# A change to a kernel

A Trainium2 kernel in raw Bass. Each change is traced through the code before it is run; then its result is given, and at the end why.

## The inputs

From the reference program:

~~~python
D_MODEL = 1024
BATCH = 1
SEQ = 256
DEPTH = 2
HEAD_DIM = 64
EPS = 1e-6
A_HEADS = 8
A_PATTERNS = ((128, 1), (512, 4), (2048, 16))
B_Q_HEADS = 8
B_KV_HEADS = 2
B_GROUP = B_Q_HEADS // B_KV_HEADS
B_WINDOW = 128
ATTN_BLOCK = 128
ROPE_THETA = 500000.0
ROT_DIM = HEAD_DIM // 4
C_HEADS = 8
C_KEY_DIM = D_MODEL // C_HEADS
C_VAL_DIM = D_MODEL // C_HEADS
C_CHUNK = 64
D_FF = (7 * D_MODEL) // 2
N_EXPERTS = 8
TOP_K = 2
MOE_BLOCK = 128
N_EVEN = (DEPTH + 1) // 2
N_ODD = DEPTH // 2
A_WIDTH = A_HEADS * HEAD_DIM
B_Q_WIDTH = B_Q_HEADS * HEAD_DIM
B_KV_WIDTH = B_KV_HEADS * HEAD_DIM
IN_ATTN = 3 * A_WIDTH + B_Q_WIDTH + 2 * B_KV_WIDTH
MIX_ATTN = A_WIDTH + B_Q_WIDTH
C_K_WIDTH = C_HEADS * C_KEY_DIM
C_V_WIDTH = C_HEADS * C_VAL_DIM
IN_REC = 2 * C_K_WIDTH + 2 * C_V_WIDTH
kernel_name = "hybrid_dilated_swa_hgrn2_moe"
~~~

The reference program's inputs, by name, type and shape:

~~~text
x: float32 [1, 256, 1024]
positions: int32 [1, 256]
g_mix: float32 [2, 1024]
g_ffn: float32 [2, 1024]
g_final: float32 [1024]
w_in_attn: float32 [1, 1024, 2304]
w_out_attn: float32 [1, 1024, 1024]
attn_sinks: float32 [1, 8]
w_in_rec: float32 [1, 1024, 4096]
rec_lower_bounds: float32 [2, 1024]
rec_norm_g: float32 [1, 1024]
w_out_rec: float32 [1, 1024, 1024]
w_gate_dense: float32 [1, 1024, 3584]
w_up_dense: float32 [1, 1024, 3584]
w_down_dense: float32 [1, 3584, 1024]
w_router: float32 [1, 1024, 8]
w_gate_moe: float32 [1, 8, 1024, 3584]
w_up_moe: float32 [1, 8, 1024, 3584]
w_down_moe: float32 [1, 8, 3584, 1024]
~~~

## The kernel

This version passes the check below. Parts that the changes do not touch are left out, as marked.

~~~python
from contextlib import ExitStack
import numpy as np
import concourse.bass as bass
from concourse import mybir
ALU = mybir.AluOpType
ACT = mybir.ActivationFunctionType
AX = mybir.AxisListType
F32 = mybir.dt.float32
F32R = mybir.dt.float32r
I32 = mybir.dt.int32
U32 = mybir.dt.uint32
U8 = mybir.dt.uint8
P = 128
TT = 2
TOK = P * TT
D = 1024
KC = D // P
EPS = 1e-6
HD = 64
AH, BH, KVH = 8, 8, 2
WIN_A, WIN_B = 128, 127
ROT = 16
THETA = 500000.0
CH = 8
FF = 3584
NE = 8
CAP = 128
UNIT = 2048
BLK = 512
RAW = 7
SPL = 3
FB = FF // BLK
FCH = FF // P
FFN_UNITS = 4 * FB + FCH // 2
LEAD = RAW + SPL
AHEAD = 3
LEVELS = 7
BIG = 3.0e38
SCALE = HD ** -0.5
GATE, UP, TR, YB = 0, 2, 4, 6
TB = (4, 5, 2, 3)
OWN = (2, 3, 4, 7)
OB = (5, 6, 4, 7)
SB, PB, VB = (0, 1), 2, (4, 5)
QKT = (0, 1, 2, 3, 6, 7, 3)
OUT_A = ((3, 6), (7, 0))
FILLER = {0: (6, 0, 0, 4), 1: (6, 1, 0, 4), 2: (7, 0, 0, 4), 3: (7, 1, 0, 4), 4: (8, 0, 0, 4), 5: (8, 1, 0, 4),
          8: (9, 0, 0, 2), 9: (9, 1, 0, 2), 11: (9, 0, 2, 4), 12: (9, 1, 2, 4),
          13: (10, 0, 0, 2), 14: (10, 0, 2, 4), 16: (10, 1, 0, 2), 17: (10, 1, 2, 4)}
SPLIT_AT = {2: 10, 4: 11, 8: 12, 13: 13}
LAST = ((TR, TR + 1), (GATE, UP))
OUT_R = ((0, 1), (6, 7))
class Tally:
    def __init__(self):
        self.count, self.per, self.var = {}, {}, None
    def at(self, key, less=0):
        c = self.count.get(key, 0) - less
        p = self.per.get(key, 0)
        return c if self.var is None or not p else self.var * p + c
    def step(self, key, by=1):
        self.count[key] = self.count.get(key, 0) + by
        return self.at(key)
    def enter(self, var, per):
        self.var, self.per, self.start = var, per, dict(self.count)
    def leave(self, rounds):
        for k in set(self.count) | set(self.per):
            got = self.count.get(k, 0) - self.start.get(k, 0)
            assert got == self.per.get(k, 0), (k, got, self.per.get(k, 0))
        self.count, self.var = dict(self.start), rounds
def spread(ap, dim, n):
    shape = list(ap.shape)
    assert shape[dim] == 1
    shape[dim] = n
    return ap.broadcast_to(shape)
def col_blocks(w, c0, n):
    v = w.rearrange("(k p) f -> p k f", p=P)
    return [v[:, h * 4:h * 4 + 4, c0:c0 + n] for h in range(2)]
def build(nc, x, positions, g_mix, g_ffn, g_final, w_in_attn, w_out_attn, attn_sinks, w_in_rec,
# ... lines 79 to 81 left out
    with ctx:
        def sb(name, shape, dt=F32):
            return ctx.enter_context(nc.sbuf_tensor(name, shape, dt))
        def sem(name):
            return ctx.enter_context(nc.semaphore(name))
# ... lines 87 to 89 left out
        X = sb("X", [P, TT, D])
        U = sb("U", [P, TT, D])
        t_hi = sb("t_hi", [P, KC, TOK], F32R)
        t_lo = sb("t_lo", [P, KC, TOK], F32R)
# ... lines 94 to 102 left out
        col = sb("col", [P, 56])
# ... lines 104 to 111 left out
        epsc = sb("epsc", [P, 4])
# ... lines 113 to 115 left out
        ST = sb("ST", [P, TOK], F32R)
# ... lines 117 to 130 left out
        bank = [ctx.enter_context(nc.psum_tensor(f"bank{i}", [P, BLK], F32)) for i in range(8)]
        def w_at(a, n):
            return work[:, a:a + n]
        NH = 2 * AH + BH + 2 * KVH + AH
# ... lines 135 to 149 left out
        V = w_at(11264, 2048).rearrange("p (t n) -> p t n", t=TT)
# ... lines 151 to 153 left out
        H = w_at(0, TT * FF).rearrange("p (t f) -> p t f", t=TT)
# ... lines 155 to 158 left out
        S = w_at(8704, TOK).rearrange("p (t c) -> p t c", t=TT)
        SL = w_at(8960, TOK).rearrange("p (t c) -> p t c", t=TT)
# ... lines 161 to 163 left out
        sent = nc.dram_tensor("sent", [(2 * NE + 1) * CAP, D], F32).ap()
        done = nc.dram_tensor("done", [2 * NE * CAP, D], F32).ap()
        outb = w_at(0, TT * D).rearrange("p (t n) -> p t n", t=TT)
        def outputs_at(t_part, h_part, j):
            return t_part[:, j, :] if j >= AH // 2 else h_part[:, j // 2, j % 2 * TOK:(j % 2 + 1) * TOK]
        def proj_place(nb, t, src):
            first = (0, AH, 28, 2 * AH, 2 * AH + BH)[nb]
            if nb == 3:
                return (proj[:, t, first:first + 8, :].rearrange("p (j a) d -> p a j d", a=2),
                        src[:].rearrange("p (a j d) -> p a j d", a=2, j=4))
            h = 4 if nb == 4 else 8
            return proj[:, t, first:first + h, :], src[:, 0:h * HD].rearrange("p (h d) -> p h d", h=h)
# ... lines 176 to 184 left out
        free = [sem(f"free{i}") for i in range(8)]
# ... lines 186 to 192 left out
        th_done = sem("th_done")
# ... lines 194 to 242 left out
        FILLS = {GATE: 4, GATE + 1: 3 + 1, UP: 4, UP + 1: 3 + 1, TR: 4, TR + 1: 3, YB: 1, YB + 1: 1}
        FULLS = {GATE + 1: 1, UP + 1: 1, TR: 4, TR + 1: 3}
        ROUND = dict([(f"fill{b}", c) for b, c in FILLS.items()] + [(f"full{b}", c) for b, c in FULLS.items()],
                     unit=FFN_UNITS)
        def level_bank(i, hf):
            return 4 + (1 + 2 * i + hf) % 4
        Y_FREED = (13, 14)
        ZEROED = 2 * NE - 1 + NE + 1
# ... lines 251 to 257 left out
            def load(src, k):
                seen = n.step("unit")
                if k >= RAW:
                    sp.wait_ge(lo_done, n.at("unit", RAW))
                shape = src.shape
                dst = raw[:, k % RAW, :]
                if len(shape) == 4:
                    dst = dst.rearrange("p (e k n) -> p e k n", e=1, k=shape[2])
                else:
                    dst = dst.rearrange("p (k n) -> p k n", k=shape[1])
                sp.dma_start(dst, src).then_inc(loaded[k % RAW], 16)
# ... lines 269 to 273 left out
            def expert_unit(u, e):
                if u >= 4 * FB:
                    return dv[:, bass.ds(e, 1), u - 4 * FB]
                b, h = u // 4, u % 2
                return (gv, uv)[u % 4 // 2][:, bass.ds(e, 1), 4 * h:4 * h + 4, b * BLK:(b + 1) * BLK]
# ... lines 279 to 298 left out
        def _(pool):
            pool.memset(ident[:], 0.0).then_inc(pool_seq, 1)
            pool.memset(tri[:], 1.0).then_inc(pool_seq, 1)
            pool.memset(ones[:], 1.0).then_inc(consts, 1)
            pool.memset(epsc[:, 0:1], EPS).then_inc(consts, 1)
            pool.memset(epsc[:, 1:2], float(np.pi / 2)).then_inc(consts, 1)
            pool.wait_ge(pool_seq, 2)
            pool.affine_select(out=ident[:], in_=ident[:], compare_op=ALU.not_equal, fill=1.0, base=0,
# ... lines 307 to 322 left out
            for r in range(1, 2 * NE):
                pool.dma_start(sent[r * CAP:(r + 1) * CAP, :], zeros).then_inc(zeroed, 16)
            for r in range(NE - 1, 2 * NE):
                pool.dma_start(done[r * CAP:(r + 1) * CAP, :], zeros).then_inc(zeroed, 16)
            pool.wait_ge(zeroed, 16 * ZEROED)
            pool.dma_start(sent[2 * NE * CAP:, :], zeros).then_inc(y_stored, 16)
            for hf in range(2):
                pool.wait_ge(fg_done, 4 * (hf + 1))
# ... lines 331 to 354 left out
            seq = [2]
            def link(ins):
                ins.then_inc(pool_seq, 1)
                seq[0] += 1
                pool.wait_ge(pool_seq, seq[0])
# ... lines 360 to 418 left out
        def _(act):
            n = Tally()
            def link(ins):
                ins.then_inc(act_seq, 1)
                act.wait_ge(act_seq, n.step("seq"))
            def wait_full(b):
                n.step(f"fill{b}")
                act.wait_ge(full[b], n.step(f"full{b}"))
            def wait_units(k, *banks):
                saw_product(*banks)
                act.wait_ge(unit_done, unit_at(k))
            def unit_at(k):
                return k if n.var is None else n.var * FFN_UNITS + k
            def saw_product(*banks):
                for b in banks:
                    n.step(f"fill{b}")
            def drained(*banks):
                for b in banks:
                    act.wait_ge(free[b], n.at(f"fill{b}"))
            def saw(*banks):
                for b in banks:
                    n.step(f"fill{b}")
                    n.step(f"full{b}")
            def split_to(k):
                while n.count.get("u", 0) < k:
                    u = n.count["u"] = n.count.get("u", 0) + 1
                    n.step("unit")
                    r = (u - 1) % RAW
                    act.wait_ge(loaded[r], n.step(f"loaded{r}", 16))
                    if u > SPL:
                        act.wait_ge(unit_done, n.at("unit", SPL))
                    for half, signal in ((slice(0, UNIT // 2), hi_half), (slice(UNIT // 2, UNIT), hi_done)):
                        act.activation(w_hi[:, (u - 1) % SPL, half], raw[:, r, half], ACT.Copy).then_inc(signal, 1)
            act.dma_start(rows[0:16, :], g_mix.rearrange("l (k p) -> (l k) p", p=P)).then_inc(gain_in, 16)
            act.dma_start(rows[16:32, :], g_ffn.rearrange("l (k p) -> (l k) p", p=P)).then_inc(small_in, 16)
# ... lines 454 to 460 left out
            def rms(k):
                for t in range(TT):
                    link(act.activation(U[:, t, :], X[:, t, :], ACT.Square, accum_out=ss[:, k, t:t + 1]))
                act.activation(ss[:, k, 2:4], ss[:, k, 0:2], ACT.Sqrt, scale=1.0 / D,
                               bias=epsc[:, 0:1]).then_inc(sq_done, 1)
            def t_hi_part(gain, first=None, parts=range(4)):
                for j in parts:
                    if j == 2 and first is not None:
                        split_to(first + 1)
                    wait_full(TB[j])
                    for c in range(2):
                        k = 2 * j + c
                        act.activation(t_hi[:, k, :], bank[TB[j]][:, c * TOK:(c + 1) * TOK], ACT.Copy,
                                       scale=col[:, gain + k:gain + k + 1]).then_inc(th_done, 1)
            saw(6, 7)
            act.wait_ge(consts, 12)
# ... lines 477 to 486 left out
            act.activation(rope[:, 6, :, :], rope[:, 4, :, :], ACT.Sin, scale=-1.0,
                           bias=epsc[:, 1:2]).then_inc(rope_s, 1)
            act.wait_ge(wr_in, 16)
            act.activation(wr_hi, wr[:], ACT.Copy).then_inc(wr_hi_d, 1)
            def place(nb, b):
                to, src = proj_place(nb, 0, bank[b])
                act.activation(to, src, ACT.Copy, scale=ss[:, 0, 4:5]).then_inc(free[b], 1)
            def qk_copy(j):
                c = min(2, 13 - 2 * j)
                act.activation(qkT[:, 2 * j:2 * j + c, :],
                               bank[QKT[j]][:, 0:c * TOK].rearrange("p (c n) -> p c n", c=c),
                               ACT.Copy).then_inc(free[QKT[j]], 1)
            for nb in range(2):
                split_to(nb + 2 + SPL)
# ... lines 501 to 514 left out
            for s in range(AH + BH + 3):
# ... lines 516 to 519 left out
                if s - 3 >= 0 and (s - 3) % 2 == 1:
                    j = (s - 3) // 2
                    saw_product(VB[j % 2])
                    act.wait_ge(pv_done, 2 * j + 2)
                    act.activation(outputs_at(t_hi, h_hi, j), bank[VB[j % 2]][:, 0:TOK], ACT.Copy).then_inc(oh_done, 1)
                if 0 <= s - 2 < AH + BH:
                    h = s - 2
                    wait_full(PB)
                    if h >= 2:
                        act.wait_ge(pv_done, h - 1)
                    act.activation(pT[:, h % 2, :], bank[PB][:, 0:3 * P], ACT.Copy).then_inc(free[PB], 1)
                if s < AH + BH:
                    k, g = s % 3, s >= AH
# ... lines 533 to 538 left out
                    if g:
                        act.activation(att[:, k, 8:10], att[:, k, 10:12], ACT.Exp,
                                       scale=SCALE).then_inc(ex_ready, 1)
                if s == 4:
                    saw_product(7)
                    wait_units(8, 6)
                    place(3, 6)
                if s == 6:
                    wait_units(9, 3)
                    for t in range(TT):
                        to, src = proj_place(4, t, bank[3][:, t * 256:(t + 1) * 256])
                        ins = act.activation(to, src, ACT.Copy, scale=ss[:, 0, 4 + t:5 + t])
                    ins.then_inc(free[3], 1)
                if s == AH - 1:
                    wait_full(QKT[6])
                    qk_copy(6)
                if s in SPLIT_AT:
                    split_to(SPLIT_AT[s])
            def out_proj(base, banks):
                split_to(base + 4)
                saw_product(*banks[0], *banks[1])
            def next_stage(k, gain, base, x_banks):
                split_to(base + 2)
                t_hi_part(gain, parts=(0, 1))
                if k < 3:
                    split_to(base + SPL)
                t_hi_part(gain, parts=(2, 3))
                drained(*x_banks)
                rms(k)
                act.wait_ge(rs_done, k + 1)
            out_proj(9, OUT_A)
            next_stage(1, 16, 13, OUT_A[0] + OUT_A[1])
            def ffn_dense(base):
                for b in range(FB):
                    split_to(base + 4 * b + 5)
                    wait_units(base + 4 * b + 2, GATE, GATE + 1)
                    for t in range(TT):
                        act.activation(H[:, t, b * BLK:(b + 1) * BLK], bank[GATE + t][:], ACT.Silu,
                                       scale=ss[:, 1, 4 + t:5 + t]).then_inc(free[GATE + t], 1)
                    saw_product(UP, UP + 1)
                    if b == FB - 1:
                        for g in range(2):
                            hidden_hi(g)
                for g in range(2, 14):
                    split_to(base + 28 + g - 2 + 1 + SPL)
# ... lines 584 to 586 left out
            def hidden_hi(g):
                wait_full(TR + g % 2)
                act.activation(h_hi[:, g % 2, :], bank[TR + g % 2][:], ACT.Copy).then_inc(hh_done, 1)
            ffn_dense(13)
            next_stage(2, 8, 55, (YB, YB + 1, GATE, GATE + 1))
# ... lines 592 to 608 left out
            def evict(nb):
                saw_product(2 * nb % 4, 2 * nb % 4 + 1)
                act.wait_ge(unit_done, 63 + 2 * nb + 2)
                cs = slice(nb % 2 * BLK, (nb % 2 + 1) * BLK)
                for t in range(TT):
                    act.activation((V if nb < 2 else U)[:, t, cs], bank[2 * nb % 4 + t][:],
                                   ACT.Copy if nb < 2 else ACT.Silu,
                                   scale=ss[:, 2, 4 + t:5 + t]).then_inc(free[2 * nb % 4 + t], 1)
            def squares(t):
                for f4 in (2 * t, 2 * t + 1):
                    wait_full(OB[f4])
                    act.activation(sq[:, f4, :], bank[OB[f4]][:], ACT.Square).then_inc(osq_done, 1)
# ... lines 621 to 630 left out
            act.wait_ge(oss_done, 4)
            act.activation(ss16[:, 1], ss16[:, 0], ACT.Sqrt, scale=1.0 / P, bias=epsc[:, 0:1]).then_inc(ostd_done, 1)
            evict(2)
            split_to(70 + SPL)
            t_hi_part(32, parts=(0, 1))
            evict(3)
            split_to(72 + SPL)
            t_hi_part(32, parts=(2, 3))
            out_proj(71, OUT_R)
            next_stage(3, 24, U0, OUT_R[0] + OUT_R[1])
            saw(0, 1)
            split_to(U0 + AHEAD)
            act.dma_start(gf[:], g_final.rearrange("(o n) -> o n", o=1).broadcast_to([P, D])).then_inc(gf_in, 16)
            saw(4, 5)
            act.wait_ge(rt_d, 1)
            act.activation(rt[:, 5, :, 0:1], rt[:, 4, :, 0:1], ACT.Exp).then_inc(rt_e, 1)
            def gather_hi():
                for m, b in enumerate((GATE + 1, UP + 1)):
                    wait_full(b)
                    for c in range(4):
                        k = 4 * m + c
                        act.activation(t_hi[:, k, 0:CAP], bank[b][:, c * P:(c + 1) * P], ACT.Copy,
                                       scale=col[:, 24 + k:25 + k]).then_inc(th_done, 1)
            gather_hi()
            act.wait_ge(rounds_in, 1)
            assert (n.count[f"fill{YB}"], n.count[f"fill{YB + 1}"]) == Y_FREED
            before = act.value_load(nrounds[0:1, 1:2], min_val=NE - 1, max_val=2 * NE - 1)
            def expert(last):
                act.activation(epsc[:, 2:3], epsc[:, 0:1], ACT.Silu)
                for b in range(FB):
                    split_to(U0 + 4 * b + 5)
                    wait_units(U0 + 4 * b + 2, GATE + b % 2)
                    act.activation(H[:, 0, b * BLK:(b + 1) * BLK], bank[GATE + b % 2][:],
                                   ACT.Silu).then_inc(free[GATE + b % 2], 1)
                    saw_product(UP + b % 2)
                    if last and b == 3:
                        wait_full(TR)
                        act.activation(ST[:], bank[TR][:, 0:TOK], ACT.Copy).then_inc(free[TR], 1)
                for g in range(2):
                    hidden_hi(g)
                split_to(U0 + 28 + SPL)
                if not last:
                    gather_hi()
                for g in range(2, 7):
                    split_to(U0 + 28 + 2 * (g - 2) + 2 + SPL)
                    hidden_hi(g)
                split_to(U0 + FFN_UNITS + (0 if last else AHEAD))
            with act.Fori(0, before) as i:
# ... lines 679 to 681 left out
                wait_units(U0 + FFN_UNITS, YB, YB + 1)
                act.activation(ybuf[:, 0:BLK], bank[YB][:], ACT.Copy).then_inc(free[YB], 1)
                n.count["u"] = U0 + AHEAD
                n.leave(before)
            expert(True)
            act.activation(epsc[:, 2:3], epsc[:, 0:1], ACT.Sqrt)
            act.wait_ge(y_half, 1)
            act.activation(y_hi[0], bank[YB][:].rearrange("p (c n) -> p c n", c=4), ACT.Copy).then_inc(yh_done, 1)
            act.wait_ge(unit_done, unit_at(U0 + FFN_UNITS))
            act.activation(y_hi[1], bank[YB + 1][:].rearrange("p (c n) -> p c n", c=4), ACT.Copy).then_inc(yh_done, 1)
            saw_product(YB, YB + 1)
            def part_square(t, m):
                saw(LAST[t][m])
                drained(LAST[t][m])
                ms = slice(m * BLK, (m + 1) * BLK)
                act.activation(U[:, t, ms], X[:, t, ms], ACT.Square,
                               accum_out=ss[:, 4, 2 * m + t:2 * m + t + 1]).then_inc(part_sq, 1)
# ... lines 699 to 707 left out
        def _(dve):
            n = Tally()
            def link(ins):
                ins.then_inc(dve_seq, 1)
                dve.wait_ge(dve_seq, n.step("seq"))
            def wait_full(b):
                n.step(f"fill{b}")
                dve.wait_ge(full[b], n.step(f"full{b}"))
            def wait_units(k, *banks):
                saw_product(*banks)
                dve.wait_ge(unit_done, unit_at(k))
            def unit_at(k):
                return k if n.var is None else n.var * FFN_UNITS + k
            def saw_product(*banks):
                for b in banks:
                    n.step(f"fill{b}")
            def drained(*banks):
                for b in banks:
                    dve.wait_ge(free[b], n.at(f"fill{b}"))
            def saw(*banks):
                for b in banks:
                    n.step(f"fill{b}")
                    n.step(f"full{b}")
            def split_to(k):
                while n.count.get("u", 0) < k:
                    u = n.count["u"] = n.count.get("u", 0) + 1
                    n.step("unit")
                    s, r = (u - 1) % SPL, (u - 1) % RAW
                    for half, ready, signal in ((slice(0, UNIT // 2), hi_half, lo_half),
                                                (slice(UNIT // 2, UNIT), hi_done, lo_done)):
                        dve.wait_ge(ready, n.at("unit"))
                        dve.tensor_tensor(w_lo[:, s, half], raw[:, r, half], w_hi[:, s, half].bitcast(F32),
                                          ALU.subtract).then_inc(signal, 1)
            def inverse_rms(k):
                dve.wait_ge(sq_done, k + 1)
                dve.reciprocal(ss[:, k, 4:6], ss[:, k, 2:4]).then_inc(rs_done, 1)
                dve.wait_ge(rs_done, k + 1)
            def t_lo_part(gain, first=None, parts=range(4)):
                for j in parts:
                    if j == 2 and first is not None:
                        split_to(first + 1)
                    wait_full(TB[j])
                    dve.wait_ge(th_done, n.step("th", 2))
                    for c in range(2):
                        k = 2 * j + c
# ... lines 753 to 755 left out
                        if c == 1:
                            ins.then_inc(free[TB[j]], 1)
            dve.wait_ge(consts, 12)
            dist = mi[:, 0, :]
# ... lines 760 to 766 left out
            dve.wait_ge(full[6], 1)
            dve.tensor_copy(col[:, 0:16], bank[6][:, 0:16]).then_inc(free[6], 1)
            dve.wait_ge(free[6], 1)
            t_lo_part(0, first=0)
            dve.wait_ge(full[7], 1)
            dve.tensor_copy(col[:, 16:56], bank[7][:, 16:56]).then_inc(free[7], 1)
            dve.wait_ge(free[7], 1)
            split_to(SPL)
# ... lines 775 to 794 left out
            link(dve.tensor_tensor(lbc[:, 1, :], col[:, 40:48], lbc[:, 0, :], ALU.subtract))
            dve.tensor_tensor(lbc[:, 2, :], col[:, 48:56], lbc[:, 0, :], ALU.subtract).then_inc(lb_d, 1)
            dve.wait_ge(pos_in, 16 * TT)
            link(dve.tensor_copy(posf[:], posi[:]))
# ... lines 799 to 826 left out
            dve.wait_ge(wr_hi_d, 1)
            dve.tensor_tensor(wr_lo, wr[:], wr_hi.bitcast(F32), ALU.subtract).then_inc(wr_split, 1)
            def place(nb, b):
                to, src = proj_place(nb, 1, bank[b])
                dve.tensor_scalar(to, src, ss[:, 0, 5:6], None, ALU.mult).then_inc(free[b], 1)
            def rotate(h0, h1, steps):
                x1, x2 = proj[:, :, h0:h1, 0:8], proj[:, :, h0:h1, 8:16]
                sin = spread(rope[:, 5].rearrange("p t (o d) -> p t o d", o=1), 2, h1 - h0)
                cos = spread(rope[:, 6].rearrange("p t (o d) -> p t o d", o=1), 2, h1 - h0)
                r = [rp[:, i, :, h0:h1, :] for i in range(4)]
                dve.tensor_tensor(r[0], x1, cos, ALU.mult).then_inc(rope_m, 1)
                dve.tensor_tensor(r[1], x2, sin, ALU.mult).then_inc(rope_m, 1)
                dve.tensor_tensor(r[2], x2, cos, ALU.mult).then_inc(rope_m, 1)
                dve.tensor_tensor(r[3], x1, sin, ALU.mult).then_inc(rope_m, 1)
                dve.wait_ge(rope_m, steps + 4)
                dve.tensor_tensor(x1, r[0], r[1], ALU.subtract).then_inc(roped, 1)
                dve.tensor_tensor(x2, r[2], r[3], ALU.add).then_inc(roped, 1)
            def qk_copy(j):
                dve.tensor_copy(qkT[:, 2 * j:2 * j + 2, :],
                                bank[QKT[j]][:].rearrange("p (c n) -> p c n", c=2)).then_inc(free[QKT[j]], 1)
# ... lines 847 to 867 left out
            for s in range(AH + BH + 3):
# ... lines 869 to 897 left out
                if 0 <= s - 1 < AH + BH:
                    h = s - 1
                    k, g = h % 3, h >= AH
                    dve.wait_ge(ex_ready, n.step("ex", 3 if g else 2))
                    if g:
                        link(dve.tensor_tensor(att[:, k, 4:6], att[:, k, 4:6], att[:, k, 8:10], ALU.add))
# ... lines 904 to 909 left out
                if s - 3 >= 0 and (s - 3) % 2 == 1:
# ... lines 911 to 913 left out
                    dve.tensor_tensor(outputs_at(t_lo, h_lo, j), bank[VB[j % 2]][:, 0:TOK],
                                      outputs_at(t_hi, h_hi, j).bitcast(F32), ALU.subtract).then_inc(free[VB[j % 2]], 1)
                if s == 4:
                    saw_product(6)
# ... lines 918 to 927 left out
            def add_halves(nb, banks):
                for c in range(2):
                    for t in range(TT):
                        cs = slice(c * 256, (c + 1) * 256)
                        xb = X[:, t, nb * BLK + c * 256:nb * BLK + (c + 1) * 256]
                        dve.tensor_tensor(xb, xb, bank[banks[t]][:, cs], ALU.add).then_inc(
                            free[banks[t]] if c else x_part, 1)
            def add_to_x(t, nb, b):
                xb = X[:, t, nb * BLK:(nb + 1) * BLK]
                dve.tensor_tensor(xb, xb, bank[b][:], ALU.add).then_inc(free[b], 1)
            def hidden_lo(g):
                wait_full(TR + g % 2)
                dve.wait_ge(hh_done, n.step("hh"))
                dve.tensor_tensor(h_lo[:, g % 2, :], bank[TR + g % 2][:], h_hi[:, g % 2, :].bitcast(F32),
                                  ALU.subtract).then_inc(free[TR + g % 2], 1)
            split_to(13)
            wait_units(12, *OUT_A[0])
# ... lines 945 to 955 left out
            def h_block(b, t, up_bank, gate_bank, rs=None):
                drained(gate_bank)
                hb = H[:, t, b * BLK:(b + 1) * BLK]
                if rs is None:
                    dve.tensor_tensor(hb, hb, bank[up_bank][:], ALU.mult).then_inc(free[up_bank], 1)
                else:
                    dve.scalar_tensor_tensor(hb, bank[up_bank][:], rs, hb, ALU.mult, ALU.mult).then_inc(free[up_bank], 1)
            base = 13
            for b in range(FB):
# ... lines 965 to 974 left out
                saw_product(GATE, GATE + 1)
                wait_units(base + 4 * b + 4, UP, UP + 1)
                for t in range(TT):
                    h_block(b, t, UP + t, GATE + t, ss[:, 1, 4 + t:5 + t])
# ... lines 979 to 997 left out
            def scale_rows(to, base, j, b):
                wait_units(base + j + 1, b)
                if base == 55 and j == 0:
                    saw_product(6)
                    for c, b in enumerate((0, 6)):
                        dve.tensor_tensor(to[:, c * TOK:(c + 1) * TOK], bank[b][:, 0:TOK], rs_row[:],
                                          ALU.mult).then_inc(free[b], 1)
                    return
                dve.tensor_tensor(to[:, j * BLK:(j + 1) * BLK].rearrange("p (c n) -> p c n", c=2),
                                  bank[b][:].rearrange("p (c n) -> p c n", c=2),
                                  spread(rs_row[:].rearrange("p (c n) -> p c n", c=1), 1, 2),
                                  ALU.mult).then_inc(free[b], 1)
            def forget(j):
                dve.wait_ge(sg_done, j + 1)
                for c in range(2):
                    hd = 2 * j + c
                    fc = fT[:, hd * TOK:(hd + 1) * TOK]
                    link(dve.tensor_scalar(fc, fc, lbc[:, 6, hd:hd + 1], lbc[:, 5, hd:hd + 1], ALU.mult, ALU.add))
                    dve.tensor_scalar(kT[:, hd * TOK:(hd + 1) * TOK], fc, -1.0, 1.0, ALU.mult,
                                      ALU.add).then_inc(fg_done, 1)
            def query(j):
                dve.wait_ge(sg_done, 4 + j + 1)
                js = slice(j * BLK, (j + 1) * BLK)
                if j == 0:
                    dve.wait_ge(zeroed, 16 * ZEROED)
                    dve.wait_ge(y_stored, 16)
                dve.tensor_tensor(aT[:, js], qT[:, js], kT[:, js], ALU.mult).then_inc(qk_done, 1)
                dve.wait_ge(qk_done, j + 1)
                dve.wait_ge(fg_done, 2 * (j + 1))
                dve.tensor_tensor(qT[:, js], qT[:, js], fT[:, js], ALU.mult).then_inc(qp_done, 1)
# ... lines 1028 to 1041 left out
            def own(j):
                wait_full(OWN[j])
                dve.tensor_tensor(aT[:, j * BLK:(j + 1) * BLK].rearrange("p (n c) -> p n c", c=P),
                                  spread(ident[:].rearrange("p (o c) -> p o c", o=1), 1, 4),
                                  bank[OWN[j]][:].rearrange("p (n c) -> p n c", c=P),
                                  ALU.mult).then_inc(free[OWN[j]], 1)
# ... lines 1048 to 1083 left out
            def o_sums(t):
                for f4 in (2 * t, 2 * t + 1):
                    saw(OB[f4])
                    dve.wait_ge(osq_done, f4 + 1)
                    dve.reduce_sum(ss16[:, 0, t, 4 * (f4 % 2):4 * (f4 % 2) + 4],
                                   sq[:, f4, :].rearrange("p (h v) -> p h v", h=4), AX.X).then_inc(oss_done, 1)
            def o_scaled(hf):
                drained(2 * hf, 2 * hf + 1)
                for t in range(TT):
                    f4 = 2 * t + hf
                    for c in range(4):
                        hd = 4 * hf + c
                        uv = U[:, t, hd * P:(hd + 1) * P]
                        ins = dve.scalar_tensor_tensor(uv, bank[OB[f4]][:, c * P:(c + 1) * P],
                                                       ss16[:, 2, t, hd:hd + 1], uv, ALU.mult, ALU.mult)
                    ins.then_inc(free[OB[f4]], 1)
            saw_product(0, 1, 2, 3, 0, 1, 2, 3)
            o_sums(0)
# ... lines 1102 to 1110 left out
            split_to(76)
            wait_units(74, *OUT_R[0])
            for t in range(TT):
                add_to_x(t, 0, OUT_R[0][t])
            split_to(77)
            t_lo_part(24, parts=(0, 1))
            wait_units(75, *OUT_R[1])
            add_halves(1, OUT_R[1])
            t_lo_part(24, parts=(2, 3))
            R = [rt[:, i] for i in range(12)]
# ... lines 1121 to 1149 left out
            drained(4)
            for t in range(TT):
                dve.tensor_scalar(S[:, t, :], slots[:], cols[:, t, 0:1], ss[:, 3, 4 + t:5 + t], ALU.is_equal,
                                  ALU.mult).then_inc(s_done, 1)
            wait_full(5)
            dve.reduce_max(cnt[:, 0:1], bank[5][:, 0:NE], AX.X).then_inc(free[5], 1)
            drained(5)
            link(dve.tensor_scalar(cnt[:, 1:2], cnt[:, 0:1], float(CAP), float(NE), ALU.is_gt, ALU.mult))
            link(dve.tensor_scalar(nrounds[:, 0:1], cnt[:, 1:2], float(NE), None, ALU.add))
            dve.tensor_scalar(nrounds[:, 1:2], cnt[:, 1:2], float(NE - 1), None, ALU.add).then_inc(rounds_in, 1)
            dve.wait_ge(rounds_in, 1)
            dve.wait_ge(rt_e, 1)
            link(dve.tensor_scalar(R[4][:, :, 1:2], R[5][:, :, 0:1], 1.0, None, ALU.add))
            link(dve.reciprocal(R[4][:, :, 2:3], R[4][:, :, 1:2]))
            dve.tensor_tensor(R[4][:, :, 3:4], R[5][:, :, 0:1], R[4][:, :, 2:3], ALU.mult).then_inc(gate_set, 1)
            def gather_lo():
                for m, b in enumerate((GATE + 1, UP + 1)):
                    wait_full(b)
                    dve.wait_ge(th_done, n.step("th", 4))
                    for c in range(4):
                        k = 4 * m + c
                        ins = dve.scalar_tensor_tensor(
                            t_lo[:, k, 0:CAP], bank[b][:, c * P:(c + 1) * P], col[:, 24 + k:25 + k],
                            t_hi[:, k, 0:CAP].bitcast(F32), ALU.mult, ALU.subtract)
                    ins.then_inc(free[b], 1)
            def scatter_add(t, banks):
                for m, b in enumerate(banks):
                    wait_full(b)
                    xb = X[:, t, m * BLK:(m + 1) * BLK]
                    dve.scalar_tensor_tensor(xb, bank[b][:], gl[:, t:t + 1], xb, ALU.mult,
                                             ALU.add).then_inc(free[b], 1)
            gather_lo()
            split_to(U0 + AHEAD)
            before = dve.value_load(nrounds[0:1, 1:2], min_val=NE - 1, max_val=2 * NE - 1)
            def expert(last):
                for b in range(FB):
                    if b == FB - 1:
                        split_to(U0 + 4 * b + 5)
                        for g in range(2):
                            hidden_lo(g)
                    split_to(U0 + 4 * b + 7)
                    saw_product(GATE + b % 2)
                    wait_units(U0 + 4 * b + 4, UP + b % 2)
                    h_block(b, 0, UP + b % 2, GATE + b % 2)
                    if last and b == 3:
                        saw(TR)
                        dve.wait_ge(y_back, 16 * 2 * TT)
                    if last and b > 2:
                        r, t = (b - 3) // 2, (b - 3) % 2
                        link(dve.scalar_tensor_tensor(X[:, t, :], back[t][r], row_f[:, 3, t, r:r + 1], X[:, t, :],
                                                      ALU.mult, ALU.add))
                if not last:
                    gather_lo()
                for g in range(2, 7):
                    split_to(U0 + 28 + 2 * (g - 2) + 2 + SPL)
                    hidden_lo(g)
                split_to(U0 + FFN_UNITS + (0 if last else AHEAD))
# ... lines 1207 to 1217 left out
            for m in range(2):
                dve.wait_ge(yh_done, m + 1)
                dve.tensor_tensor(y_lo[m], bank[YB + m][:].rearrange("p (c n) -> p c n", c=4), y_hi[m].bitcast(F32),
                                  ALU.subtract).then_inc(free[YB + m], 1)
            for m in range(2):
                for t in range(TT):
# ... lines 1224 to 1242 left out
        def _(pe):
            n = Tally()
            def open_bank(b):
                last = n.at(f"fill{b}")
                n.step(f"fill{b}")
                if not (isinstance(last, int) and last == 0):
                    pe.wait_ge(free[b], last)
            def drained(*banks):
                for b in banks:
                    pe.wait_ge(free[b], n.at(f"fill{b}"))
            def unit():
                s = n.count.get("u", 0) % SPL
                n.count["u"] = n.count.get("u", 0) + 1
                pe.wait_ge(lo_half, n.step("unit"))
                return s
            def unit_rest():
                pe.wait_ge(lo_done, n.at("unit"))
            def triple(o, lh, ll, rh, rl, start, stop):
                pe.matmul(o, lh, rh, start=start, stop=False)
                pe.matmul(o, lh, rl, start=False, stop=False)
                return pe.matmul(o, ll, rh, start=False, stop=stop)
            def transposes(rows_of, halves=((), ()), parts=range(4), early=0):
                for j in parts:
                    if j % 2 == 0 and early:
                        pe.wait_ge(x_part, early)
                    elif j % 2 == 0 or early:
                        drained(*halves[j // 2])
                    open_bank(TB[j])
                    for c in range(2):
                        for t in range(TT):
                            k = 2 * j + c
                            last = pe.transpose(bank[TB[j]][:, c * TOK + t * P:c * TOK + (t + 1) * P],
                                                rows_of[:, t, k * P:(k + 1) * P], ident[:])
                    last.then_inc(full[TB[j]], 1)
            def cols_block(banks, tiles, n_cols=BLK, units=2, fresh=()):
                for b in banks:
                    open_bank(b)
                for h in range(units):
                    if fresh:
                        drained(*fresh[h * len(fresh) // 2:(h + 1) * len(fresh) // 2])
                    col_unit(banks, tiles, h, units, n_cols)
            def col_unit(banks, tiles, h, units, n_cols=BLK):
                s = unit()
                for t in range(tiles):
                    last = col_half(banks, t, h, units, s, n_cols)
                last.then_inc(unit_done, 1)
# ... lines 1289 to 1311 left out
            def qk_transposes(j):
                open_bank(QKT[j])
                for c in range(min(2, 13 - 2 * j)):
                    for t in range(TT):
                        hp = 2 * (2 * j + c)
                        last = pe.transpose(bank[QKT[j]][:, c * TOK + t * P:c * TOK + (t + 1) * P],
                                            proj[:, t, hp:hp + 2, :].rearrange("p h d -> p (h d)"), ident[:])
                last.then_inc(full[QKT[j]], 1)
# ... lines 1320 to 1413 left out
            def hidden_transposes(g, tiles):
                open_bank(TR + g % 2)
                per = 4 // tiles
                for c in range(per):
                    for t in range(tiles):
                        f0 = (g * per + c) * P
                        last = pe.transpose(bank[TR + g % 2][:, (c * tiles + t) * P:(c * tiles + t + 1) * P],
                                            H[:, t, f0:f0 + P], ident[:])
                last.then_inc(full[TR + g % 2], 1)
# ... lines 1423 to 1459 left out
            for b in range(FB):
                if b:
                    cols_block([GATE, GATE + 1], TT)
                cols_block([UP, UP + 1], TT)
                if b == FB - 2:
                    for g in range(2):
                        hidden_transposes(g, TT)
            for b in (YB, YB + 1, GATE, GATE + 1):
                open_bank(b)
            for g in range(13):
                down_units(g, TT, (YB, YB + 1, GATE, GATE + 1), 14)
                if g + 2 < 14:
                    if g + 2 == 12:
                        drained(UP, UP + 1)
                    hidden_transposes(g + 2, TT)
            x_halves = ((YB, GATE), (YB + 1, GATE + 1))
            drained(TR + 1)
            s = unit()
            for m in range(2):
                for c in range(2):
                    if m < c:
                        unit_rest()
                    for t in range(TT):
                        if m == c == t == 1:
                            transposes(X, x_halves, parts=(0, 1), early=2)
                        hs = slice((c * TT + t) * P, (c * TT + t + 1) * P)
                        ws = slice(c * D + m * BLK, c * D + (m + 1) * BLK)
                        last = triple(bank[x_halves[m][t]][:], h_hi[:, 1, hs], h_lo[:, 1, hs], w_hi[:, s, ws],
                                      w_lo[:, s, ws], False, c == 1)
                last.then_inc((x_half, unit_done)[m], 1)
            for first in (0, 4):
                for j in range(4):
                    if first == 0 and j == 2:
                        pe.wait_ge(row_done, 2)
                        open_bank(7)
                        pe.matmul(bank[7][:, 0:TOK], ones[:], rs_row[:], start=True, stop=True).then_inc(full[7], 1)
                    if first == j == 0:
                        s = unit()
                        for part in range(4):
                            if part == 1:
                                transposes(X, x_halves, parts=(2, 3), early=4)
                            drained(TB[part])
                            if part == 2:
                                unit_rest()
# ... lines 1504 to 1546 left out
            def own_products(j):
                pe.wait_ge(qk_done, j + 1)
                open_bank(OWN[j])
                pe.matmul(bank[OWN[j]][:], ones[:], aT[:, j * BLK:(j + 1) * BLK], start=True,
                          stop=True).then_inc(full[OWN[j]], 1)
            def level_pair(i):
                for hf in range(2):
                    level(i, hf)
# ... lines 1555 to 1598 left out
            for nb in range(2):
                for b in OUT_R[nb]:
                    open_bank(b)
                s = unit()
                col_half(OUT_R[nb], 0, 0, 2, s)
                if nb == 1:
                    transposes(U, parts=(2, 3))
                col_half(OUT_R[nb], 1, 0, 2, s).then_inc(unit_done, 1)
            drained(TB[2], TB[3])
            col_unit(OUT_R[0], TT, 1, 2)
            s = unit()
            col_half(OUT_R[1], 0, 1, 2, s)
            transposes(X, OUT_R, parts=(0, 1))
            col_half(OUT_R[1], 1, 1, 2, s).then_inc(unit_done, 1)
            def warm_up(count):
                s = n.count["u"] % SPL
                pe.wait_ge(lo_done, n.at("unit") + 1)
                for j in range(count):
                    pe.matmul(bank[YB][:], t_hi[:, j % 4, 0:P], w_hi[:, s, 0:BLK], start=True, stop=True)
            pe.wait_ge(wr_split, 1)
            open_bank(0)
            open_bank(1)
            for k in range(KC):
                if k == 4:
                    transposes(X, OUT_R, parts=(2, 3), early=6)
                    warm_up(7)
                if k % 2 == 0:
                    drained(TB[k // 2])
                for t in range(TT):
                    for part in (t_hi, t_lo):
                        last = pe.matmul(bank[t][:, 0:2 * NE], part[:, k, t * P:(t + 1) * P], wr16[:, k, :],
                                         start=k == 0 and part is t_hi, stop=k == KC - 1 and part is t_lo)
                    if k == KC - 1:
                        last.then_inc(full[t], 1)
            open_bank(4)
            open_bank(5)
            warm_up(8)
            pe.wait_ge(mask_done, 1)
            pe.matmul(bank[4][:, 0:2 * NE], tri[:], mk[:, 1:3, :], start=True, stop=False)
            pe.matmul(bank[4][:, 0:2 * NE], ones[:], mk[:, 0:2, :], start=False, stop=True).then_inc(full[4], 1)
            pe.matmul(bank[5][:, 0:NE], ones[:], mk[:, 1, :], start=True, stop=False)
            pe.matmul(bank[5][:, 0:NE], ones[:], mk[:, 2, :], start=False, stop=True).then_inc(full[5], 1)
            warm_up(4)
            def gather():
                pe.wait_ge(s_done, TT)
                for m, b in enumerate((GATE + 1, UP + 1)):
                    open_bank(b)
                    for c in range(4):
                        k = 4 * m + c
                        for t in range(TT):
                            last = pe.matmul(bank[b][:, c * P:(c + 1) * P], X[:, t, k * P:(k + 1) * P],
                                             S[:, t, :], start=t == 0, stop=t == TT - 1)
                    last.then_inc(full[b], 1)
            def row_transposes():
                pe.wait_ge(row_block, n.step("row", 16))
                for m, b in enumerate((GATE + 1, UP + 1)):
                    open_bank(b)
                    for c in range(4):
                        k = 4 * m + c
                        last = pe.transpose(bank[b][:, c * P:(c + 1) * P], xrow[:, k * P:(k + 1) * P], ident[:])
                    last.then_inc(full[b], 1)
            gather()
            pe.wait_ge(rounds_in, 1)
            before = pe.value_load(nrounds[0:1, 1:2], min_val=NE - 1, max_val=2 * NE - 1)
            def expert(last):
                for b in range(FB):
                    cols_block([GATE + b % 2], 1, fresh=(GATE + 1, UP + 1) if b == 0 else ())
                    cols_block([UP + b % 2], 1)
                    if last and b == 2:
                        pe.wait_ge(last_done, TT)
                        open_bank(TR)
                        for t in range(TT):
                            one_hot = pe.transpose(bank[TR][:, t * P:(t + 1) * P], SL[:, t, :], ident[:])
                        one_hot.then_inc(full[TR], 1)
                    if b == FB - 2:
                        for g in range(2):
                            hidden_transposes(g, 1)
                if not last:
                    row_transposes()
                open_bank(YB)
                open_bank(YB + 1)
                for g in range(7):
                    down_units(g, 1, (YB, YB + 1), 7, split_end=last and g == 6)
                    if g + 2 < 7:
                        if g + 2 == 6:
                            drained(UP)
                        hidden_transposes(g + 2, 1)
# ... lines 1686 to 1701 left out
_INS = ["x", "positions", "g_mix", "g_ffn", "g_final", "w_in_attn", "w_out_attn", "attn_sinks", "w_in_rec",
        "rec_lower_bounds", "rec_norm_g", "w_out_rec", "w_gate_dense", "w_up_dense", "w_down_dense",
        "w_router", "w_gate_moe", "w_up_moe", "w_down_moe"]
def kernel(**inputs):
# ... lines 1706 to 1711 left out
    for name in _INS:
        a = _np.ascontiguousarray(inputs[name])
        arrays[f"in_{name}_dram"] = a
        args.append(nc.dram_tensor(f"in_{name}_dram", a.shape, _mybir.dt.from_np(a.dtype), kind="ExternalInput").ap())
    shape = inputs["x"].shape
    out = nc.dram_tensor("out_0_dram", shape, _mybir.dt.float32, kind="ExternalOutput").ap()
# ... lines 1718 to 1721 left out
~~~

## The check

Each version is built for the chip and then run in the instruction-level simulator with its race detector on. The run must end, and the outputs must be finite and agree with the reference within bounds. A version can fail by a data race, a semaphore race, a deadlock, NaN or inf, wrong values, a read of memory that it has not written, or a refusal by the build. The simulator fills memory that was never written with NaN and refuses most reads of bytes that still belong to an earlier tile.

## Change 1, to the kernel above

~~~diff
--- before.py
+++ after.py
@@ -562,6 +562,8 @@
                 t_hi_part(gain, parts=(0, 1))
                 if k < 3:
                     split_to(base + SPL)
+                else:
+                    act.activation(epsc[:, 2:3], epsc[:, 0:1], ACT.Sqrt)
                 t_hi_part(gain, parts=(2, 3))
                 drained(*x_banks)
                 rms(k)
@@ -1165,9 +1167,9 @@
             def gather_lo():
                 for m, b in enumerate((GATE + 1, UP + 1)):
                     wait_full(b)
-                    dve.wait_ge(th_done, n.step("th", 4))
                     for c in range(4):
                         k = 4 * m + c
+                        dve.wait_ge(th_done, n.step("th"))
                         ins = dve.scalar_tensor_tensor(
                             t_lo[:, k, 0:CAP], bank[b][:, c * P:(c + 1) * P], col[:, 24 + k:25 + k],
                             t_hi[:, k, 0:CAP].bitcast(F32), ALU.mult, ALU.subtract)
@@ -1480,8 +1482,8 @@
                     if m < c:
                         unit_rest()
                     for t in range(TT):
-                        if m == c == t == 1:
-                            transposes(X, x_halves, parts=(0, 1), early=2)
+                        if m == c == 1:
+                            transposes(X, x_halves, parts=(t,), early=2)
                         hs = slice((c * TT + t) * P, (c * TT + t + 1) * P)
                         ws = slice(c * D + m * BLK, c * D + (m + 1) * BLK)
                         last = triple(bank[x_halves[m][t]][:], h_hi[:, 1, hs], h_lo[:, 1, hs], w_hi[:, s, ws],
@@ -1618,11 +1620,13 @@
             pe.wait_ge(wr_split, 1)
             open_bank(0)
             open_bank(1)
+            drained(TB[0], TB[1])
             for k in range(KC):
+                if k == 2:
+                    transposes(X, OUT_R, parts=(2, 3), early=6)
                 if k == 4:
-                    transposes(X, OUT_R, parts=(2, 3), early=6)
-                    warm_up(7)
-                if k % 2 == 0:
+                    warm_up(3)
+                if k >= 4 and k % 2 == 0:
                     drained(TB[k // 2])
                 for t in range(TT):
                     for part in (t_hi, t_lo):
~~~

### Trace

1. The hunks in order.
 - Hunk 1: `next_stage` with k = 3 issues a one-column ACT Sqrt, reading `epsc[:, 0:1]` and writing `epsc[:, 2:3]`.
 - Hunk 2: `gather_lo` waits on `th_done` once per chunk c instead of once per bank. Banks 1 and 3 (`GATE + 1`, `UP + 1`), `t_hi`, `t_lo`.
 - Hunk 3: in the last dense down unit, part 0 of the X transposes goes before the t = 0 triple and part 1 before the t = 1 triple. Banks 4 and 5, `x_part`, `free[6]`, `free[0]`.
 - Hunk 4: in the router loop, the drains of banks 4 and 5 move in front, transposes of parts 2 and 3 move from k = 4 to k = 2, and `warm_up(7)` becomes `warm_up(3)`.

2. Hunk 1. Is the operand ready, and does anyone read the result? `epsc` is F32 `[P, 4]`. Column 0 is written by the pool with `.then_inc(consts, 1)`, and ACT has passed `act.wait_ge(consts, 12)`. Column 2 is otherwise written only by ACT, in `expert` (`ACT.Silu`) and after `expert(True)` (`ACT.Sqrt`). No printed line reads it. Between the new write and the next one stand `rms(3)` with its linked squares, `rs_done`, the splits and `gather_hi`. The Trainium skill's ScalarE page calls that queue strict FIFO, and `link` waits for later ACT instructions to complete before the Silu. The input is 1e-6, so the square root is finite. The instruction carries no semaphore, so no count shifts. Closed.

3. Hunk 3, semaphores. With `parts=(0,), early=2`, j = 0 takes `if j % 2 == 0 and early: pe.wait_ge(x_part, early)`. The value 2 comes from `add_halves(0, ...)` at c = 0 for t = 0 and 1, which covers X columns 0..255. Part 0 reads k = 0 and 1, exactly those columns.
 With `parts=(1,)`, j = 1 takes the `elif ... or early` branch and drains `halves[0]` = (6, 0). Those frees come from c = 1, columns 256..511, which are k = 2 and 3. Data order holds.

4. Hunk 3, can PE stop for ever? The DVE adds for half 0 need the m = 0 products, whose last triple increments `x_half`. That triple is issued before m = 1 begins. The DVE caller is in a left-out span, but the old code also needed `x_part >= 2` and banks 6 and 0 free before the unit's `unit_done`, so the new wait asks for no event that depends on the moved t = 0 triple. That triple writes bank `x_halves[1][0]` = 7 and is consumed only after `unit_done`.
 The transposes go to banks 4 and 5, away from open groups in 7 and 1, so no zero region is cleared. `open_bank(4)` and `open_bank(5)` run in the same order with the same counts. ACT may write `t_hi` k = 0 and 1 earlier, but the pending triple reads `h_hi`, `h_lo` and `w_*`, which are not `t_hi`. The h_hi declaration is left out. Closed on the printed lines.

5. Hunk 4, k = 0 to 3. `drained(4, 5)` needs DVE `t_lo_part(24, parts=(0, 1))`, whose sources are the transposes already issued in the middle of the OUT_R[1] unit. DVE does this before `wait_units(75, *OUT_R[1])`, so it does not wait on the router. k = 0 and 1 read part 0, and k = 2 and 3 read part 1. Both are drained up front, so leaving out the k = 2 drain exposes nothing.

6. Hunk 4, transposes at k = 2. j = 2 waits for `x_part >= 6`: four from the dense stage and two from `add_halves(1, OUT_R[1])`. DVE reaches that after freeing banks 4 and 5 and after unit 75, all issued earlier. X columns 512..767 are then final, matching k = 4 and 5. j = 3 drains banks 6 and 7, giving the rest of X.
 Banks 2 and 3 are opened in the old order. Router groups stay open in banks 0 and 1, with no shared bank. ACT then writes `t_hi` k = 4..7 while PE reads k = 2 and 3: different bytes. The older OUT_R readers of k = 4..7 come before the transposes on PE, and matmuls complete in program order.

7. Hunk 4, k = 4 to 7. `k >= 4 and k % 2 == 0` drains TB[2] = 2 at k = 4 and TB[3] = 3 at k = 6. Those cover `t_hi` and `t_lo` of k = 4, 5 and 6, 7. `warm_up(3)` writes bank YB = 6, drained by the j = 3 transposes. It reads `t_hi` k = 0, 1, 2, already written. Its `lo_done` target is one unit ahead, and DVE has run `split_to(77)`. Fewer warm-up matmuls change no count. This hunk closes.

8. Hunk 2, counts. `gather_hi` increments `th_done` once after each of four activations per bank. Before, DVE stepped by 4 per bank; now it steps 1, 2, 3, 4 and then 5, 6, 7, 8. The total remains 8 per gather, so a loop's per-round `th` amount is still met. One engine increments this semaphore, in order, so value c + 1 proves chunk c of `t_hi` is written. The last DVE op on the bank still follows all four ACT reads, so `free[b]` is not early. Data values are right.

9. Hunk 2, the PSUM bank. Which engines touch bank 1 once `th_done` reaches the first value? ACT runs, back to back, `act.activation(t_hi[:, k, 0:CAP], bank[b][:, c * P:(c + 1) * P], ...)` for c = 0, 1, 2, 3. At base + 1 only c = 0 has completed. DVE may then start `dve.scalar_tensor_tensor(... bank[b][:, 0:128] ...)`, while ACT is reading columns 128..255 of the same bank on the same 128 partitions. No line orders DVE chunk 0 against ACT chunk 1. At base + 2, DVE chunk 1 faces ACT chunk 2, and at base + 3, chunk 2 faces chunk 3. Only chunk 3 is free of ACT. Bank 3 repeats this.

10. Do disjoint columns, or the fact that both sides only read, excuse this? The Trainium skill's PSUM page says no: ScalarE and VectorE on one bank and quadrant collide even for read with read and at disjoint columns; the hardware does not arbitrate, and readers mostly get wrong data. Each bank is 2 KiB, 512 fp32, so all four 128-column chunks lie in one bank. The old wait, `n.step("th", 4)`, was what kept the two engines apart.
 The printed code keeps this separation elsewhere: `hidden_lo` waits for `hh_done`, `h_block` drains the gate bank, and the y_lo copy waits for `yh_done`. Whether the detector counts two reads of a bank is not shown by the kernel text, so certainty is limited.

11. Weighing. Hunks 1, 3 and 4 preserve their values, counts and progress. Hunk 2 preserves addresses and data dependencies but lets ACT and DVE read bank 1, and then bank 3, with nothing between them. It is met first at the initial `gather_lo`, right after the router, and repeats in every round. The overlap is likely because ACT's next read directly follows the increment that releases DVE. The forecast is a PSUM bank conflict, with a pass remaining possible if the check takes unordered reads as harmless.

Verdict before the run: it fails with a data race (chance of passing: 43 in 100).

### Result

The version failed with a data race.

~~~text
PsumBankConflict: PSUM bank conflict (core 0): DVE READ(bank1) and the earlier Activation READ(bank1) both use PSUM bank 1, partitions 0-31, and nothing orders them: the earlier instruction is Activation instruction #351 and engine DVE is only synchronized with Activation instructions through #348.
Prior Instruction I-1588 : ACT Activation out=[dt.float32r@t_hi_set+768:[[2048, 128], [1, 128]]] in=[dt.float32@bank1_set+384:[[512, 128], [1, 128]], 0, dt.float32@col_set+27:[[56, 128], [1, 1]], 0] func=ActivationFunctionType.Copy  update:S[th_done]++1
Current Instruction I-3440 : DVE TensorScalarPtr wait:S[th_done]>=41 out=[dt.float32r@t_lo_set:[[2048, 128], [1, 128]]] in=[dt.float32@bank1_set:[[512, 128], [1, 128]], dt.float32@col_set+24:[[56, 128], [1, 1]], dt.float32@t_hi_set:[[2048, 128], [1, 128]]] op0=AluOpType.mult reverse0=False op1=AluOpType.subtract reverse1=False apply_transpose=False is_tensor_scalar_addr=False is_scalar_tensor_tensor=True is_tensor_tensor_scan=False negate_second_output=False 
~~~

## Trying a fix

Step 9 found it. `S[th_done]>=41` releases DVE instruction I-3440 on bank 1, columns 0 to 127, while I-1588 may still be reading from column 384, `col` 27, hence chunk 3. The bank needs all four ACT reads counted before its first DVE read, as the old wait with 4 did.

~~~diff
--- before.py
+++ after.py
@@ -1168,7 +1168,7 @@
                 for m, b in enumerate((GATE + 1, UP + 1)):
                     wait_full(b)
+                    dve.wait_ge(th_done, n.step("th", 4))
                     for c in range(4):
                         k = 4 * m + c
-                        dve.wait_ge(th_done, n.step("th"))
                         ins = dve.scalar_tensor_tensor(
                             t_lo[:, k, 0:CAP], bank[b][:, c * P:(c + 1) * P], col[:, 24 + k:25 + k],
~~~

With one wait for four increments, every ACT read of bank 1 or bank 3 precedes the first DVE read of it. The total stays 8 per gather, so the loop's tally holds, and ACT never waits on these DVE reads before finishing its four. The remaining risk is a second fault in the moved transposes or drains of hunks 3 and 4, which this message could have hidden; steps 3 to 7 found none, so a pass is likely. Chance of passing: 88 in 100.

The patched version passed the check.

The pass confirms that one wait for four increments per bank is enough, with the rest of change 1 in place; the patched version was not run on a chip. The patch cures the fault with real ordering. It gives up the whole of hunk 2, and with it the overlap of DVE chunks with later ACT chunks of the same bank. Hunks 1, 3 and 4 passed together; none was tested alone.

## Why change 1 failed

Two engines may not be in one PSUM bank on the same 32-partition quadrant at once, even when both read and their columns are disjoint; the Trainium skill's PSUM page states this, and the check enforces it. Before the change, `n.step("th", 4)` ahead of the chunk loop kept DVE out until ACT had left the bank.

A run on a chip would probably be harmed: that page reports ScalarE-read with VectorE-read collisions on 20 of 20 executes when the two streams overlapped, and says that colliding readers mostly get wrong data.

The trace in hindsight. The forecast was right. Steps 9 and 10 decided it and hold. Two supporting remarks are off, though neither changes a conclusion. Step 2 credits the strict FIFO queue to the ScalarE page, but the PSUM and TensorE pages state it. Step 10 counts `h_block` among the places that keep two engines off one bank, but there DVE reads only the up bank, and `drained(gate_bank)` orders the data in `H`. Step 9 pairs each DVE chunk with the next ACT chunk; the message shows chunk 0 unordered against c = 3 as well. The result settles step 10's doubt: the check does count two reads. Step 4 rested partly on a left-out DVE span and the unseen `h_hi` declaration; the patched version keeps hunks 1, 3 and 4 as they are and passed the simulator.

To carry over. When a cross-engine wait that covered a whole PSUM bank is split into per-chunk waits, check that every access of the other engine to that bank on the same 32-partition quadrants, reads at other columns included, is ordered before or after this engine's access, and not only the chunk whose data is needed.
